# A change to a kernel

A Trainium2 kernel in raw Bass. Each change is traced through the code before it is run; then its result is given, and at the end why.

## The inputs

From the reference program:

~~~python
D_MODEL = 2048
BATCH = 1
SEQ = 256
DEPTH = 1
DEC_BATCH = 8
DEC_SEQ = 1
PAST_LEN = 2048
PAGE_SIZE = 128
HEAD_DIM = 128
MIX_WIDTH = D_MODEL
NSA_WIDTH = MIX_WIDTH // 2
GDN_WIDTH = MIX_WIDTH - NSA_WIDTH
NSA_HEADS = NSA_WIDTH // HEAD_DIM
NSA_KV_HEADS = max(1, NSA_HEADS // 4)
NSA_GROUP = NSA_HEADS // NSA_KV_HEADS
KV_WIDTH = NSA_KV_HEADS * HEAD_DIM
CMP_BLOCK = 32
SEL_BLOCK = 64
CMP_PER_SEL = SEL_BLOCK // CMP_BLOCK
SEL_TOPN = 16
WINDOW = 512
NSA_Q_BLOCK = 64
CMP_HIDDEN = HEAD_DIM
GDN_HEADS = GDN_WIDTH // HEAD_DIM
CONV_WIDTH = 4
GDN_CHUNK = 64
PEER_HEADS = 8
PEER_NKEYS = 128
PEER_N_EXPERTS = PEER_NKEYS * PEER_NKEYS
PEER_QDIM = 256
PEER_TOPK = 16
PEER_BLOCK = 128
NORM_EPS = 1e-6
NEG_INF = -1e30
FORCE_SCORE = 1e4
IN_SPLITS = (NSA_WIDTH, 2 * KV_WIDTH, 2 * KV_WIDTH, 2 * KV_WIDTH, 3 * NSA_HEADS,
             3 * GDN_WIDTH, GDN_WIDTH, GDN_HEADS, GDN_HEADS)
IN_COLS = sum(IN_SPLITS)
kernel_name = 'hybrid_nsa_gdn_peer_adaln_step'
~~~

The reference program's inputs, by name, type and shape:

~~~text
x_prompt: float32 [1, 256, 2048]
x_sample: float32 [8, 1, 2048]
cache_cmp_kv: float32 [1, 160, 128, 2, 2, 128]
cache_sel_kv: float32 [1, 160, 128, 2, 2, 128]
state_win_kv: float32 [1, 8, 512, 2, 2, 128]
state_conv: float32 [1, 8, 3, 3072]
state_gdn: float32 [1, 8, 8, 128, 128]
page_table: int32 [8, 16]
c_prompt: float32 [1, 2048]
c_sample: float32 [8, 2048]
w_ada: float32 [1, 2048, 12288]
b_ada: float32 [1, 12288]
norm_mix: float32 [1, 2048]
norm_ffn: float32 [1, 2048]
w_in: float32 [1, 2048, 6696]
cmp_pe: float32 [1, 2, 32, 128]
cmp_w1: float32 [1, 2, 32, 128, 128]
cmp_b1: float32 [1, 2, 128]
cmp_w2: float32 [1, 2, 128, 128]
conv_w: float32 [1, 4, 3072]
gdn_a_log: float32 [1, 8]
gdn_dt_bias: float32 [1, 8]
gdn_norm: float32 [1, 128]
w_out: float32 [1, 2048, 2048]
peer_wq: float32 [1, 2048, 2048]
peer_keys: float32 [1, 2, 128, 128]
peer_u: float32 [1, 16384, 2048]
peer_v: float32 [1, 16384, 2048]
final_norm: float32 [2048]
~~~

## The kernel

This version passes the check below. Parts that the changes do not touch are left out, as marked.

~~~python
from contextlib import ExitStack
import numpy as np
import concourse.bass as bass
from concourse import mybir
from concourse.alu_op_type import AluOpType as ALU
F32 = mybir.dt.float32
I32 = mybir.dt.int32
U32 = mybir.dt.uint32
ACT = mybir.ActivationFunctionType
AX = mybir.AxisListType.X
P = 128
D = 2048
KD = D // P
# ... lines 14 to 16 left out
TC = T + NB
# ... lines 18 to 37 left out
B_Q, B_CK, B_CV, B_SK, B_SV, B_WK, B_WV, B_GQ, B_GK, B_GV, B_Z, NBLK = 0, 8, 10, 12, 14, 16, 18, 20, 28, 36, 44, 52
# ... lines 39 to 44 left out
SLOT = 4096
RING = 4
# ... lines 47 to 63 left out
LATE = """
# ... lines 65 to 67 left out
    pt_part dve_steps item_used samp_consts ranked samp_ready scmp_mm samp_top
# ... lines 69 to 76 left out
    rest_in0 rest_in1 rest_moved rest_sum rest_used third_T third_moved third_square
    third_squares third_sum
""".split()
def layer_program(nc, io, outs):
    ctx = ExitStack()
    with ctx:
        sb = lambda name, shape, dt=F32: ctx.enter_context(nc.sbuf_tensor("sb_" + name, shape, dt))
        made = {}
        def sem(name):
            if name not in made:
                made[name] = sem(CLEARED[LATE.index(name)]) if name in LATE else ctx.enter_context(nc.semaphore(name))
            return made[name]
        ring = sb("ring", [P, RING, SLOT])
        xT = sb("xT", [P, KD * TC])
        hT = sb("hT", [P, KD * TC])
        pT = sb("pT", [P, NBLK * TC])
# ... lines 93 to 112 left out
        xT3, hT3, pT3 = v3(xT, 0, KD, TC), v3(hT, 0, KD, TC), v3(pT, 0, NBLK, TC)
# ... lines 114 to 131 left out
        w1 = pT[:, 0:2 * SLOT]
# ... lines 133 to 139 left out
        bias_rows = pT[:, 2 * SLOT:2 * SLOT + 2 * HD]
        full = [sem(f"slot_full{j}") for j in range(RING)]
# ... lines 142 to 144 left out
        def step(eng, s, ins, by=1):
# ... lines 146 to 148 left out
        def mark(s, ins, by=1):
# ... lines 150 to 156 left out
        USERS.update({in_seq(m): ("proj_sum", 8 + 2 * m + 2) for m in range(IN_ITEMS + QKV_ITEMS)})
        seq_full = lambda i: 16 * (i // RING + 1)
        ada_banks = lambda g: (2, 3) if g in (0, 2) else (4, 5)
        def bank(i):
            return ps[:, i, :]
        def slot_free(sp, i):
            if i >= RING:
                used, count = USERS[i - RING]
                sp.wait_ge(sem(used), count)
        def load_ada(sp, n):
# ... lines 167 to 169 left out
            sp.dma_start(ring[:, i % RING, :].rearrange("p (k n) -> p k n", k=4),
                         io["w_ada"][0].rearrange("(k p) n -> p k n", p=P)[:, 4 * kq:4 * kq + 4, 1024 * g:1024 * g + 1024]).then_inc(full[i % RING], 16)
        def pe_ada(pe, n):
            g, kq = divmod(n, 4)
            i = ada_seq(n)
            pe.wait_ge(full[i % RING], seq_full(i))
            if kq == 0 and g >= 2:
                pe.wait_ge(sem("modrow_moved"), 2 * (g - 1) if g < 4 else 2 * g)
            w = ring[:, i % RING, :].rearrange("p (k n) -> p k n", k=4)
# ... lines 179 to 200 left out
        def sp_mods(sp):
            sp.dma_start(pagesb[:], io["page_table"].rearrange("(a b) c -> a (b c)", a=1)).then_inc(sem("pages_in"), 16)
            for n in range(ADA_FIRST):
                load_ada(sp, n)
        def act_setup(act):
            act.dma_start(prow[0:96, 0:P], io["b_ada"][0].rearrange("(a p) -> a p", p=P)).then_inc(sem("params_in"), 16)
            act.dma_start(prow[0:96, P:2 * P], io["conv_w"][0].rearrange("i (a p) -> (i a) p", p=P)).then_inc(sem("params_in"), 16)
            for i, name in enumerate(("norm_mix", "norm_ffn")):
                act.dma_start(prow[16 * i:16 * i + 16, 2 * P:3 * P], io[name][0].rearrange("(a p) -> a p", p=P)).then_inc(sem("params_in"), 16)
            act.dma_start(prow[32:48, 2 * P:3 * P], io["final_norm"].rearrange("(a p) -> a p", p=P)).then_inc(sem("params_in"), 16)
            act.dma_start(prow[48:49, 2 * P:3 * P], io["gdn_norm"]).then_inc(sem("params_in"), 16)
            act.dma_start(prow[49:51, 2 * P:3 * P], io["cmp_b1"][0]).then_inc(sem("params_in"), 16)
            act.dma_start(prow[51:115, 2 * P:3 * P], io["cmp_pe"][0].rearrange("s l d -> (s l) d")).then_inc(sem("params_in"), 16)
            act.dma_start(crow[0:1, :], io["c_prompt"]).then_inc(sem("cond_in"), 16)
            act.dma_start(crow[1:9, :], io["c_sample"]).then_inc(sem("cond_in"), 16)
            xp = io["x_prompt"][0].rearrange("(t p) d -> t p d", p=P)
            act.dma_start(xrow, xp[0]).then_inc(sem("x_in"), 16)
            act.dma_start(xrow2, xp[1]).then_inc(sem("x2_in"), 16)
            act.dma_start(xrow_s, io["x_sample"].rearrange("b t d -> (b t) d")).then_inc(sem("xs_in"), 16)
            for s in range(2):
                act.dma_start(w1[:, s * SLOT:(s + 1) * SLOT].rearrange("p (l e) -> p l e", e=HD),
                              io["cmp_w1"][0, s].rearrange("l d e -> d l e")).then_inc(sem("w1_in"), 16)
# ... lines 223 to 280 left out
        def pe_mods(pe):
# ... lines 282 to 291 left out
            for q in range(4):
                pe_norm(pe, 1, q, hT3)
# ... lines 294 to 333 left out
        full_base = [192] * RING
# ... lines 335 to 339 left out
        def act_norm(act, n, squares, x_ready, m_shift, bk=0):
# ... lines 341 to 345 left out
            for k in range(KD):
                act.wait_ge(sem("h_scaled"), KD * (n - 1) + k + 1)
                act.activation(hT3[:, k, 0:T], hT3[:, k, 0:T], ACT.Identity, bias=mod3[:, m_shift + k, 0:1]).then_inc(sem("h_prompt"), 1)
# ... lines 349 to 354 left out
        def dve_norm(dve, n, normT, m_shift, m_scale):
# ... lines 356 to 360 left out
            step(dve, c, dve.tensor_tensor(hT3[:, :, T:TC], xT3[:, :, T:TC], rstd[:, T:TC].unsqueeze(1).to_broadcast([P, KD, NB]), ALU.mult))
            step(dve, c, dve.tensor_tensor(hT3[:, :, T:TC], hT3[:, :, T:TC], scl3[:, :, 1:9], ALU.mult))
            dve.tensor_tensor(hT3[:, :, T:TC], hT3[:, :, T:TC], mod3[:, m_shift:m_shift + KD, 1:9], ALU.add).then_inc(sem("h_sample"), 1)
            for k in range(KD):
                dve.scalar_tensor_tensor(hT3[:, k, 0:T], xT3[:, k, 0:T], scl3[:, k, 0:1], rstd[:, 0:T], ALU.mult, ALU.mult
# ... lines 366 to 370 left out
        def item_src(w, first):
            return w.rearrange("(k p) n -> p k n", p=P)[:, :, bass.ds(first, 256)]
        def pe_item(pe, slot, full_n, n, rhs3):
            pe.wait_ge(full[slot], full_n)
            for c in range(2):
                pe.wait_ge(sem("proj_moved"), n + (c + 1))
                for k in range(KD):
                    mm = pe.matmul(bank(c)[:, 0:TC], ring[:, slot, k * 256 + c * P:k * 256 + (c + 1) * P], rhs3[:, k, :],
                                   start=k == 0, stop=k == KD - 1)
                mm.then_inc(sem("proj_sum"), 1)
        def pe_project(pe, G0, n0, items, rhs3, base=full_base):
            item = lambda slot, full_n, n: pe_item(pe, slot, full_n, n, rhs3)
            rounds = items // RING
            with pe.Fori(0, rounds) as i:
                for j in range(RING):
                    G = G0 + j
                    item(G % RING, i * 16 + (base[G % RING] + 16 * (G // RING + 1)), i * 8 + (n0 + 2 * j))
            for m in range(rounds * RING, items):
                G = G0 + m
                item(G % RING, base[G % RING] + 16 * (G // RING + 1), n0 + 2 * m)
        w_in = io["w_in"][0]
        G_IN, G_QKV = 0, 16
        G_NEXT = 26
        def load_in(sp, m):
# ... lines 395 to 397 left out
            sp.dma_start(ring[:, i % RING, :].rearrange("p (k n) -> p k n", k=KD), item_src(w_in, first)).then_inc(full[i % RING], 16)
# ... lines 399 to 409 left out
        def act_in(act):
            act_norm(act, 1, hT3, lambda a, q: a.wait_ge(sem("x_moved"), 12), M_SH1)
# ... lines 412 to 417 left out
        def pe_in(pe):
            pe.sem_inc(sem("proj_sum"), 8)
            pe.wait_ge(sem("wsm_in"), 32)
            for k in range(KD):
                h_ready(pe, 1, k)
                mm = pe.matmul(bank(2)[0:40, 0:TC], wsm[:, k * 40:(k + 1) * 40], hT3[:, k, :], start=k == 0, stop=k == KD - 1)
            mm.then_inc(sem("gates_fm"), 1)
            for m in range(IN_ITEMS):
                i = in_seq(m)
                pe_item(pe, i % RING, seq_full(i), 2 * m, hT3)
# ... lines 428 to 437 left out
            pe_project(pe, G_QKV, 32, 10, hT3)
        def dve_in(dve):
# ... lines 440 to 444 left out
            for m in range(IN_ITEMS):
                for half in range(2):
                    dve.wait_ge(sem("proj_sum"), 8 + 2 * m + half + 1)
# ... lines 448 to 463 left out
        mix3 = hT3
# ... lines 465 to 479 left out
        def sp_delta(sp):
            sp.wait_ge(sem("proj_sum"), 8 + 52)
            for i in range(2):
                j = (G_NEXT + i) % RING
                sp.dma_start(ring[:, j, :].rearrange("p (a e) -> p a e", e=HD),
                             io["state_gdn"][0, 4 * i:4 * i + 4].rearrange("b h d e -> d (b h) e")).then_inc(full[j], 16)
        def act_early(act):
            act.wait_ge(sem("x_moved"), 12)
            act.wait_ge(sem("mod_part"), 1)
            act.dma_start(srows, io["state_conv"][0].rearrange("b i c -> (b i) c")).then_inc(sem("state_in"), 16)
            act.dma_start(decay_in[:, 0:8], io["gdn_a_log"].to_broadcast([P, 8])).then_inc(sem("decay_in"), 16)
            act.dma_start(decay_in[:, 8:16], io["gdn_dt_bias"].to_broadcast([P, 8])).then_inc(sem("decay_in"), 16)
# ... lines 492 to 530 left out
        def act_conv(act):
# ... lines 532 to 538 left out
            for n in range(20):
                act.wait_ge(sem("proj_sum"), 8 + 32 + n + 1)
# ... lines 541 to 551 left out
        def act_delta_gates(act):
            act.wait_ge(sem("conv_silu"), 24)
            act.wait_ge(sem("csilu"), 1)
            act.wait_ge(sem("proj_sum"), 8 + 52)
            for q in range(4):
                act.activation(hT3[:, 4 * q:4 * q + 4, :], qkv3[:, 4 * q:4 * q + 4, :], ACT.Square).then_inc(sem("qk_squares"), 1)
# ... lines 558 to 566 left out
        def pe_delta_norm(pe):
            for b in range(16):
                if b % 4 == 0:
                    pe.wait_ge(sem("qk_squares"), b // 4 + 1)
                mm = pe.matmul(bank(0)[0:16, 0:TC], unit16[:, b, :], hT3[:, b, :], start=b == 0, stop=b == 15)
# ... lines 572 to 786 left out
        def pool_delta(pool):
# ... lines 788 to 790 left out
            pool.dma_start(outs["conv_s"][0, :, 0:2], io["state_conv"][0, :, 1:3]).then_inc(sem("conv_copied"), 16)
# ... lines 792 to 805 left out
        state_slot = [(G_NEXT + i) % RING for i in range(2)]
        def dve_step(dve):
# ... lines 808 to 834 left out
            for q in range(17):
# ... lines 836 to 840 left out
                if q >= 1:
# ... lines 842 to 844 left out
                    s = ring[:, state_slot[g // 8], (g % 8) * 512:(g % 8 + 1) * 512]
# ... lines 846 to 855 left out
        def pe_step(pe):
# ... lines 857 to 861 left out
            for p in range(64):
                if p % 32 == 0:
                    pe.wait_ge(full[state_slot[p // 32]], full_base[state_slot[p // 32]] + 16 * ((G_NEXT + p // 32) // RING + 1))
                g, t4 = p % 4, p // 4
                mm = pe.matmul(bank(4 + t4 // 4)[32 * g:32 * g + 32, (t4 % 4) * P:(t4 % 4 + 1) * P], W(2 * p, 32),
                               ring[:, state_slot[p // 32], (p % 32) * P:(p % 32 + 1) * P], start=True, stop=True)
# ... lines 868 to 893 left out
        def act_step(act):
# ... lines 895 to 902 left out
            for p in range(32, 64):
                s = ring[:, state_slot[1], (p - 32) * P:(p - 31) * P]
# ... lines 905 to 910 left out
        def pool_step(pool):
            pool.wait_ge(sem("step_ks"), 1)
            pool.wait_ge(sem("egb_ready"), 1)
            s = ring[:, state_slot[0], :].rearrange("p (a e) -> p a e", e=HD)
            pool.tensor_tensor(s, s, B2(egb[:, 0:32], HD), ALU.mult).then_inc(sem("decayed"), 1)
            for i in range(2):
                pool.wait_ge(sem("outer_added"), 8 * (i + 1))
                pool.dma_start(outs["gdn_s"][0, 4 * i:4 * i + 4].rearrange("b h d e -> d (b h) e"),
                               ring[:, state_slot[i], :].rearrange("p (a e) -> p a e", e=HD)).then_inc(sem("states_out"), 16)
# ... lines 920 to 935 left out
        def old(n):
            r = pT[:, dead[0]:dead[0] + n]
# ... lines 938 to 949 left out
        def full_at(eng, G):
            eng.wait_ge(full[G % RING], full_base[G % RING] + 16 * (G // RING + 1))
# ... lines 952 to 963 left out
        def pool_att(pool):
            for b in range(NB):
                pool.dma_start(outs["win_s"][0, b, 0:WIN - 1].rearrange("(a w) s h d -> a (w s h d)", a=7),
                               io["state_win_kv"][0, b, 1:WIN].rearrange("(a w) s h d -> a (w s h d)", a=7)).then_inc(sem("win_copied"), 16)
# ... lines 968 to 976 left out
        def sp_w1(sp):
            for s in range(2):
                sp.wait_ge(sem("proj_sum"), 8 + 52)
                sp.dma_start(ring[:, (G_W1 + s) % RING, :].rearrange("p (l e) -> p l e", e=HD),
                             io["cmp_w1"][0, s].rearrange("l d e -> d l e")).then_inc(full[(G_W1 + s) % RING], 16)
        def sp_w2(sp):
            sp.wait_ge(sem("delta_mixed"), 1)
            sp.dma_start(w2b.rearrange("p (s d) -> p s d", s=2), io["cmp_w2"][0].rearrange("s e d -> e s d")).then_inc(sem("w2b_in"), 16)
        def pe_kv(pe):
# ... lines 986 to 997 left out
            for s in range(2):
                full_at(pe, G_W1 + s)
                for l4 in range(CMP // 4):
                    for g in range(4):
                        l = 4 * l4 + g
                        mm = pe.matmul(bank(4)[32 * g:32 * g + 16, s * P:(s + 1) * P], cmpk[:, (s * CMP + l) * 16:(s * CMP + l + 1) * 16],
                                       ring[:, (G_W1 + s) % RING, l * HD:(l + 1) * HD], start=l4 == 0, stop=l4 == CMP // 4 - 1)
# ... lines 1005 to 1120 left out
                dve.wait_ge(sem("o_mm_att"), i + 1)
                dve.tensor_copy(mix3[:, h, col(t)], bank(7)[:, 0:P]).then_inc(sem("o_moved"), 1)
            tops(0)
            tops(1)
            for i in range(N_ATT):
                t, h = divmod(i, HEADS)
                nk = P * (t + 1)
                s, total = score[i % 3], stat[1][i % 3]
                dve.wait_ge(sem("exp_done"), 3 * (i + 1))
                step(dve, c, dve.reciprocal(total, total))
                step(dve, c, dve.tensor_tensor(total, total, gates[:, t * 24 + 3 * h:t * 24 + 3 * h + 3], ALU.mult))
                two = s[:, 0:2 * nk].rearrange("p (a k) -> p a k", a=2)
                dve.tensor_tensor(two, two, B2(total[:, 1:3], nk), ALU.mult)
                dve.scalar_tensor_tensor(s[:, 512:520], s[:, 512:520], total[:, 0:1], cseen3[:, t, :], ALU.mult, ALU.mult).then_inc(sem("p_ready"), 1)
                if i + 2 < N_ATT:
                    tops(i + 2)
                if i >= 1:
                    move(i - 1)
            move(N_ATT - 1)
        def sp_states_stored(sp):
            sp.wait_ge(sem("states_out"), 32)
            sp.sem_inc(sem("states_done"), 1)
        ssel, swin, scmp = work[0:ROWS, 0:PAST + 1], work[0:ROWS, 2112:2112 + WIN + 1], work[0:ROWS, 2628:2692]
        gsel, gselT, sel_b = work[0:ROWS, 2692:2708], work[0:16, 2708:2772], work[0:NB, 2772:2836]
        sel_bh = [work[0:NB, 2836:2900], work[0:NB, 2900:2964]]
        headmask, gatesel = work[0:ROWS, 2964:2972], work[0:ROWS, 2972:2996]
        KT = v3(work, 4608, 4, 512)
        PTc = work[0:NC, 6656:6720]
        ndiag = [work[0:ROWS, 6720:6784], work[0:ROWS, 6784:6848]]
        vnew = [work[0:ROWS, 6848:6976], work[0:ROWS, 6976:7104]]
        qpad, wdist, endist = pT[:, 0:PAIRS * 68], pT[0:ROWS, 1088:1600], pT[0:ROWS, 1600:1664]
        tri = pT[0:PAIRS, 1664:1664 + NSEL * NSEL].rearrange("p (a b) -> p a b", b=NSEL)
        third_slot = pT[:, 2816:2816 + D]
        beats = work[0:PAIRS, 0:NSEL * NSEL].rearrange("p (a b) -> p a b", b=NSEL)
        sdist3, PTs3, PTw3 = pT3[0:ROWS, 20:36, 0:P], pT3[:, 20:36, 0:96], pT3[:, 36:40, 0:96]
        unfold = [pT3[:, 40 + h, 0:96] for h in range(KVH)]
        pvs = [pT3[:, 42 + 2 * i:44 + 2 * i, 0:P] for i in range(2)]
        pvw = v3(work, 4608, 2 * NB, P)
        nslope, sgate = cols("nslope", 1)[0:ROWS], cols("sgate", 3)[0:ROWS]
        stop_, stotal = cols("stop", 3)[0:ROWS], cols("stotal", 3)[0:ROWS]
        s33, rank1, rank2 = (cols(n, NSEL)[0:PAIRS] for n in ("s33", "rank1", "rank2"))
        sbias = cols("sbias", NSEL)[0:ROWS]
        new_k = cols("new_k", 4 * NB)
        new_q = v3(unit16.rearrange("p a b -> p (a b)"), P, HEADS, NB)
        mix_s = params[:, 0:KD * NB + 24]
        mix_s3 = v3(mix_s, 0, KD, NB)
        G_OUT = G_NEXT + 4
# ... lines 1168 to 1175 stand in the diff
        paged = lambda i: 4 <= i < 20 or 24 <= i < N_HALVES
        half_count = lambda i: sum(128 if paged(k) else 16 for k in range(i % 3, i + 1, 3))
        ACT_PAGES = (1, 3, 5, 7)
        def half_free(eng, i):
            if i >= 3:
                eng.wait_ge(sem("item_used"), i - 2)
        def page_of(i, pp):
            if i < 20:
                q, pair_ = divmod(i - 4, 4)
                return (2 * pair_ + pp // 4) * PAGES + 4 * q + pp % 4
            return (i - 24) // 2 * PAGES + (i % 2) * 8 + pp
        def load_pages(eng, i, pages):
            half_free(eng, i)
            for pp in pages:
                page = eng.value_load(pagesb[0:1, page_of(i, pp):page_of(i, pp) + 1], min_val=0, max_val=NPHYS - 1)
                eng.dma_start(half_slot[i % 3][:, pp * 256:(pp + 1) * 256],
                              io["cache_sel_kv"][0, bass.ds(page, 1), :, 0 if i < 20 else 1].rearrange("a t h d -> (a t) (h d)")
                              ).then_inc(half_in[i % 3], 16)
        def sp_samp(sp):
            win = io["state_win_kv"][0].rearrange("b (t p) s h d -> p (b t) s (h d)", p=P)
            sp.wait_ge(sem("rest_used"), 2 * KD)
            sp.wait_ge(sem("keyscore_mm"), 2 * HEADS)
            for i in range(N_HALVES):
                if paged(i):
                    load_pages(sp, i, [pp for pp in range(8) if pp not in ACT_PAGES])
                else:
                    half_free(sp, i)
                    sp.dma_start(half_slot[i % 3].rearrange("p (a c) -> p a c", c=256),
                                 win[:, 8 * (i % 20):8 * (i % 20) + 8, 0 if i < 20 else 1]).then_inc(half_in[i % 3], 16)
            for k in range(N_THIRD):
                i = N_HALVES + k
                half_free(sp, i)
                sp.dma_start(half_slot[i % 3], io["w_out" if k < KD else "peer_wq"][0, (k % KD) * P:(k % KD + 1) * P, :]).then_inc(half_in[i % 3], 16)
        def pool_samp(pool):
            c = sem("samp_consts")
            step(pool, c, pool.iota(nslope.bitcast(I32), [[0, 1]], base=0, channel_multiplier=1))
            pool.wait_ge(sem("o_mm_att"), N_ATT)
            pool.wait_ge(sem("kv_out"), 96)
            step(pool, c, pool.memset(sel_bh[0], 0.0))
            step(pool, c, pool.memset(sel_bh[1], 0.0))
        def pool_samp_late(pool):
            c = sem("samp_consts")
            pool.wait_ge(sem("y_out"), 16)
            pool.wait_ge(sem("qpad_ready"), 1)
            step(pool, c, pool.iota(wdist, [[-1, WIN]], base=WIN, channel_multiplier=0, allow_small_or_imprecise_dtypes=True))
            step(pool, c, pool.memset(wdist[:, 0:1], FAR))
            step(pool, c, pool.iota(endist, [[-CMP, NC]], base=PAST - (CMP - 1), channel_multiplier=0, allow_small_or_imprecise_dtypes=True))
# ... lines 1223 to 1226 left out
        def dve_samp_consts(dve):
# ... lines 1228 to 1247 left out
            dve.tensor_copy(mix_s3[:, 8:16, :], mix3[:, 8:16, T:TC]).then_inc(sem("samp_ready"), 1)
# ... lines 1249 to 1505 left out
            for half_ in range(2):
                pe.wait_ge(sem("h_ready_s" if half_ else "samp_mixed"), 1)
                for k in range(KD):
                    i = N_HALVES + KD * half_ + k
                    half_here(pe, i)
                    for q in range(4):
                        mm = pe.matmul(bank(2)[32 * q:32 * q + 32, :], mix_s[:, 8 * k:8 * k + 32], half_slot[i % 3][:, 512 * q:512 * q + 512],
                                       start=k == 0, stop=k == KD - 1)
                    mm.then_inc(sem("item_used"), 1)
                    if k == KD - 1:
                        pe.wait_ge(sem("item_used"), i + 1)
                        pe.sem_inc(sem("third_sum"), 1)
                    yield
                pe.wait_ge(sem("third_moved"), half_ + 1)
                for i in range(4):
                    mm = pe.transpose(bank(3)[:, i * P:(i + 1) * P], third_rows[:, i * P:(i + 1) * P], ident[:])
                mm.then_inc(sem("third_T"), 1)
                yield
                if half_ == 0:
                    pe.wait_ge(sem("third_squares"), 1)
                    pe.matmul(bank(7)[:, 0:NB], ones[:], square_s, start=True, stop=True).then_inc(sem("third_square"), 1)
                    yield
            pe.wait_ge(sem("qp_ready"), 1)
            for half in range(2):
                for h in range(HEADS):
                    mm = pe.matmul(bank(5)[0:ROWS, half * P:(half + 1) * P], qp[:, (half * HEADS + h) * 64:(half * HEADS + h + 1) * 64],
                                   keysT[half][:], start=h == 0, stop=h == HEADS - 1)
            mm.then_inc(sem("keyscore_mm"), 1)
            yield
            for n in range(16, 28):
                rows_T(pe, n)
                if n % 4 == 3:
                    yield
            pe.wait_ge(sem("own_ready"), 1)
            pe.wait_ge(sem("rows_out"), len(quads))
            for q in range(4):
                if q >= 2:
                    pe.wait_ge(sem("h2_wide"), q - 1)
                pe.matmul(bank(2 + q % 2), own_row, h2s[:, 512 * q:512 * q + 512], start=True, stop=True).then_inc(sem("h2_spread"), 1)
            yield
            pe.wait_ge(sem("found_ready"), 1)
            for i in range(2):
                mm = pe.matmul(bank(5)[:, 256 + i * HEADS:256 + (i + 1) * HEADS], slot_rows[:, i].rearrange("p b k -> p (b k)"), own_head, start=True, stop=True)
            mm.then_inc(sem("experts_T"), 1)
        norm_at = {2: (0, P, v3(work, 512, KD, P), work[:, 0:144], work[:, 144:272], 2),
                   3: (P, P, v3(work, 4608, KD, P), work[:, 6656:6800], work[:, 6800:6928], 5)}
# ... lines 1552 to 1558 stand in the diff
            for q in quarters:
                act.wait_ge(sem("x1_ready"), 4 * (n - 2) + q + 1)
                act.activation(squares[:, 4 * q:4 * q + 4, :], xT3[:, 4 * q:4 * q + 4, lo:lo + w], ACT.Square).then_inc(sem("squares"), 1)
        def norm_shift(act, n):
            lo, w, squares, scl_, rstd_, bk = norm_at[n]
            act.wait_ge(sem("square_sum"), n)
            act.activation(rstd_, bank(bk)[:, 0:w], ACT.Sqrt, bias=eps_col, scale=1.0 / D).then_inc(sem("root"), 1)
            for k in range(KD):
                act.wait_ge(sem("h_scaled"), KD * (n - 1) + k + 1)
                act.activation(hT3[:, k, lo:lo + P], hT3[:, k, lo:lo + P], ACT.Identity, bias=mod3[:, M_SH2 + k, 0:1]).then_inc(sem("h_prompt"), 1)
        def norm_sum(pe, n, q):
            lo, w, squares, scl_, rstd_, bk = norm_at[n]
            pe.wait_ge(sem("squares"), 4 * (n - 1) + q + 1)
            for k in range(4 * q, 4 * q + 4):
                mm = pe.matmul(bank(bk)[:, 0:w], ones[:], squares[:, k, :], start=k == 0, stop=k == KD - 1)
            if q == 3:
                mm.then_inc(sem("square_sum"), 1)
        def norm_scale(dve, n):
            c = sem("norm_steps")
            lo, w, squares, scl_, rstd_, bk = norm_at[n]
            s3 = v3(scl_, 0, KD, 9)
            step(dve, c, dve.scalar_tensor_tensor(s3, mod3[:, M_SC2:M_SC2 + KD, :], 1.0, norm2T.unsqueeze(2).to_broadcast([P, KD, 9]), ALU.add, ALU.mult))
            dve.wait_ge(sem("root"), n)
            step(dve, c, dve.reciprocal(rstd_, rstd_))
            for k in range(KD):
                dve.scalar_tensor_tensor(hT3[:, k, lo:lo + P], xT3[:, k, lo:lo + P], s3[:, k, 0:1], rstd_[:, 0:P], ALU.mult, ALU.mult
                                         ).then_inc(sem("h_scaled"), 1)
        def sp_out(sp):
            for m in range(8):
                if m in (2, 3):
                    sp.wait_ge(sem("hpart_sum"), 1)
                elif m >= 4:
# ... lines 1591 to 1598 stand in the diff
                if m >= 4:
                    sp.wait_ge(sem("rest_used"), m - 3)
                elif m < 2:
                    sp.wait_ge(sem("page_T"), CMP_PAGES)
                else:
                    sp.wait_ge(sem("hid_sum"), 2 * NB)
                if m < KD:
                    sp.dma_start(rest_slot[m % 4], io["w_out"][0, m * P:(m + 1) * P, :]).then_inc(rest_in[m % 4], 16)
                else:
                    half, k2 = divmod(m - KD, KD // 2)
                    sp.dma_start(rest_slot[m % 4].rearrange("p (k n) -> p k n", k=2), wq_[:, 2 * k2:2 * k2 + 2, 1024 * half:1024 * half + 1024]
                                 ).then_inc(rest_in[m % 4], 16)
        def pe_out(pe):
            pe.wait_ge(sem("o_moved"), N_ATT)
            for m in range(8):
                pe.wait_ge(full[wo_slot(m)], wo_full(m))
                for c in range(2):
                    pe.wait_ge(sem("proj_moved"), 52 + 2 * m + c + 1)
                    for k in range(KD):
                        mm = pe.matmul(bank(c)[:, 0:P], ring[:, wo_slot(m), k * 256 + c * P:k * 256 + (c + 1) * P], mix3[:, k, 0:P],
                                       start=k == 0, stop=k == KD - 1)
                    mm.then_inc(sem("proj_sum"), 1)
                if m == 1:
                    pe.wait_ge(sem("keys_in"), 16)
                    for i in range(2):
                        mm = pe.transpose(bank(7)[:, i * P:(i + 1) * P], keyrow[:, i, :], ident[:])
                    mm.then_inc(sem("keys_T"), 1)
                if m in (3, 5, 7):
                    norm_sum(pe, 2, (m - 3) // 2)
            norm_sum(pe, 2, 3)
        def dve_out(dve):
            for k in range(KD):
                dve.wait_ge(sem("proj_sum"), 8 + 52 + k + 1)
                dve.scalar_tensor_tensor(xT3[:, k, 0:P], bank(k % 2)[:, 0:P], mod3[:, M_G1 + k, 0:1], xT3[:, k, 0:P], ALU.mult, ALU.add
                                         ).then_inc(sem("proj_moved"), 1)
                if k % 4 == 3:
                    dve.wait_ge(sem("proj_moved"), 2 + 52 + k + 1)
                    dve.sem_inc(sem("x1_ready"), 1)
            norm_scale(dve, 2)
        def act_out(act):
            act.wait_ge(sem("o_mm_att"), N_ATT)
            act.dma_start(keyrow, io["peer_keys"][0].rearrange("a k d -> k a d")).then_inc(sem("keys_in"), 16)
            act.wait_ge(sem("keys_T"), 1)
            for half in range(2):
                mv = act.activation(keysT[half][:], bank(7)[:, half * P:(half + 1) * P], ACT.Copy)
            mv.then_inc(sem("keys_ready"), 1)
# ... lines 1645 to 1648 left out
        h2w = pT[:, 0:D]
        h2s, g2s, x1s = cvR[0:NB, :], work[0:NB, 2600:2600 + D], work[0:NB, 4700:4700 + D]
        g2B, fnB = hT[:, 0:D], hT[:, D:2 * D]
        third_rows, square_s, rstd_s = pT[:, 2176:2688], pT[:, 2688:2696], pT[:, 2696:2704]
        third_new, third_sq = v3(pT, 2048, KD, NB), v3(pT, 4864, KD, NB)
        scl_s = v3(pT, 4992, KD, NB)
# ... lines 1655 to 1666 left out
        qT = lambda h, half: pT[:, 4096 + P * (2 * (h % 4) + half):4096 + P * (2 * (h % 4) + half) + P]
        qT0 = lambda h, half: work[:, 4992 + 256 * (h % 2) + P * half:4992 + 256 * (h % 2) + P * half + P]
        own_row = pT[0:NB, 5120:5120 + P]
        qp = pT[:, 0:2 * 512 + 64]
# ... lines 1671 to 1685 left out
        quads = [(hT3, 0, q, h2r[0]) for q in range(4)] + [(xT3, 0, q, x1r[0]) for q in range(4)]
        quads += [(hT3, 1, q, h2r[1]) for q in range(4)] + [(xT3, 1, q, x1r[1]) for q in range(4)]
# ... lines 1688 to 1692 left out
            if n >= 2:
                pe.wait_ge(sem("rows_out"), n - 1)
            for i in range(4):
                mm = pe.transpose(bank(6 + n % 2)[0:r, i * P:(i + 1) * P], src[:, 4 * q + i, lo:lo + r], ident[:])
            mm.then_inc(sem("rows_mm"), 1)
        def rows_moved(act, n):
            src, t, q, dst = quads[n]
            r = P if t is not None else NB
            act.wait_ge(sem("rows_mm"), n + 1)
            act.activation(dst[:, 4 * q:4 * q + 4, :], R3(bank(6 + n % 2))[0:r], ACT.Copy).then_inc(sem("rows_out"), 1)
        SEQ = (0, 1, NT)
        place = SEQ.index
        ENTRIES = [("u", 0, n) for n in range(SLOTS)] + [("v", 0, n) for n in range(P)]
        ENTRIES += [("u", 1, n) for n in range(SLOTS)] + [("v", 1, n) for n in range(P)]
        ENTRIES += [("u", NT, h) for h in range(HEADS)] + [("v", NT, h) for h in range(HEADS)]
        E_OF = {x: e for e, x in enumerate(ENTRIES)}
        NBUF = 6
        rbuf = [ring[:, j // 2, (j % 2) * D:(j % 2 + 1) * D] for j in range(NBUF)]
        row_in = [sem(f"row_in{j}") for j in range(NBUF)]
        done_of = lambda e: sum(x[0] == ENTRIES[e][0] for x in ENTRIES[:e + 1])
        def rows_at(kind, t, n):
            e = E_OF[kind, t, n]
            return rbuf[e % NBUF], row_in[e % NBUF], 16 * (e // NBUF + 1)
        GROUPS = [(0, 0), (0, 1), (0, 2), (0, 3), (1, 0), (1, 1), (1, 2), (1, 3), (NT, 0)]
        G_OF = {x: g for g, x in enumerate(GROUPS)}
        orow = lambda t: h2r[t] if t < NT else R3(cvR[0:NB, :])
        wcol = lambda G, j: xT3[:, 8 * (G % 2) + j // 4, 32 * (j % 4):32 * (j % 4) + 32]
        def pe_scores(pe, t, h):
            i = HEADS * t + h
            if t == 0:
                pe.wait_ge(sem("proj_moved"), 2 + 68 + 2 * h + 2)
            else:
                pe.wait_ge(sem("rest_moved"), 4 + h // 2 + 1)
            if i >= 2:
                pe.wait_ge(sem("keyscores"), i - 1)
            out = bank(2 + 2 * (h % 2)) if t == 0 else bank(5 - h % 2)
            for half in range(2):
                mm = pe.matmul(out[:, half * P:(half + 1) * P], (qT0 if t == 0 else qT)(h, half), keysT[half][:], start=True, stop=True)
            mm.then_inc(sem("keyscore_mm"), 1)
        def act_scores(act, t, h):
            i = HEADS * t + h
            act.wait_ge(sem("keyscore_mm"), i + 1)
            if i >= 2:
                act.wait_ge(sem("halves_done"), i - 1)
            out = bank(2 + 2 * (h % 2)) if t == 0 else bank(5 - h % 2)
            act.activation(ks0[h % 2], v3(out, 0, 2, P), ACT.Copy).then_inc(sem("keyscores"), 1)
# ... lines 1739 to 1751 stand in the diff
                        pe_scores(pe, 0, h - 1)
                    if h < 4:
                        rows_T(pe, 2 * h + c)
            pe_scores(pe, 0, HEADS - 1)
        def act_queries(act):
            for h in range(HEADS):
                for c in range(2):
                    act.wait_ge(sem("proj_sum"), 8 + 68 + 2 * h + c + 1)
                    act.activation(qT0(h, c), bank(c)[:, 0:P], ACT.Copy).then_inc(sem("proj_moved"), 1)
                    if c == 0 and h:
                        act_scores(act, 0, h - 1)
                    if h < 4:
                        rows_moved(act, 2 * h + c)
            act_scores(act, 0, HEADS - 1)
        def act_exp(act, t):
            act.wait_ge(sem("top_diff"), t + 1)
            b = bestv[t] if t < NT else bestv[NT][0:ROWS]
            act.activation(b, b, ACT.Exp).then_inc(sem("best_exp"), 1)
        def dve_head(dve, r, t, h, src):
            c = sem("dve_steps")
            def top16(chains):
                for lo in (0, 8):
                    for v, i_, s in chains:
                        mark(c, dve.max(out=v[:, lo:lo + 8], in_=s))
                    dve.wait_ge(c, n_static[c])
                    for v, i_, s in chains:
                        mark(c, dve.max_index(out=U32v(i_[:, lo:lo + 8]), in_max=v[:, lo:lo + 8], in_values=s))
                    dve.wait_ge(c, n_static[c])
                    if lo == 0:
                        for v, i_, s in chains:
                            mark(c, dve.match_replace(out=s, in_to_replace=v[:, 0:8], in_values=s, imm_value=LOWEST))
                        dve.wait_ge(c, n_static[c])
            top16([(topv[0:r, half], topi[t][0:r, 2 * h + half], src[half]) for half in range(2)])
            if t < NT:
                dve.sem_inc(sem("halves_done"), 1)
            mark(c, dve.tensor_copy(topf[0:r], U32v(topi[t][0:r, 2 * h:2 * h + 2])))
            step(dve, c, dve.tensor_tensor(cand[0:r], B2(topv[0:r, 0], TOPK), B1(topv[0:r, 1], TOPK), ALU.add))
            top16([(bestv[t][0:r, h], bestj[t][0:r, h], cand[0:r].rearrange("p a b -> p (a b)"))])
            ji = I32v(bestj[t][0:r, h])
            mark(c, dve.tensor_scalar(I32v(ints[0:r, 0]), ji, 4, None, ALU.logical_shift_right))
            step(dve, c, dve.tensor_scalar(I32v(ints[0:r, 1]), ji, 15, None, ALU.bitwise_and))
            step(dve, c, dve.tensor_copy(halves[0:r], I32v(ints[0:r])))
            for half in range(2):
                mark(c, dve.tensor_tensor(pick[half][0:r], B2(halves[0:r, half], TOPK), B1(iota16[0:r], TOPK), ALU.is_equal))
            dve.wait_ge(c, n_static[c])
            for half in range(2):
# ... lines 1798 to 1948 left out
        def act_rest(act):
# ... lines 1950 to 1955 left out
            for m in range(KD):
# ... lines 1957 to 1959 left out
                if k2 == KD // 2 - 1:
                    for j in range(2):
                        act.wait_ge(sem("rest_sum"), 4 + 2 * half + j + 1)
                        act.activation(R3(pT[:, 4096 + 512 * j:4608 + 512 * j]), R3(bank(rest_bank[2 * half + j])), ACT.Copy).then_inc(sem("rest_moved"), 1)
# ... lines 1964 to 1980 left out
        def pe_rest(pe):
            for k in range(KD):
                pe.wait_ge(rest_in[k % 4], rest_base[k % 4] + 16 * (k // 4 + 1))
# ... lines 1984 to 1999 left out
            for m in range(KD):
                half, k2 = divmod(m, KD // 2)
                i = KD + m
                pe.wait_ge(rest_in[i % 4], rest_base[i % 4] + 16 * (i // 4 + 1))
# ... lines 2004 to 2007 left out
                    else:
                        pe.wait_ge(sem("rows_out"), 16)
                    for bk in banks:
                        pe.matmul(bank(bk), cvR[NC:NC + 1, 0:P], cvR[NC:NC + 1, 0:512], start=True, stop=False)
                for j in range(2):
                    k = 2 * k2 + j
                    if half == 0:
                        pe.wait_ge(sem("h_prompt"), 2 * KD + k + 1)
                    for b in range(8):
                        mm = pe.matmul(bank(banks[b // 4])[:, (b % 4) * P:(b % 4 + 1) * P], rest_slot[i % 4][:, 1024 * j + b * P:1024 * j + (b + 1) * P],
                                       hT3[:, k, P:T], start=False, stop=k == KD - 1 and b % 4 == 3)
                        if k == KD - 1 and b == 3:
                            mm.then_inc(sem("rest_sum"), 1)
                mm.then_inc(sem("rest_used"), 1)
                if k2 == KD // 2 - 1:
                    pe.wait_ge(sem("rest_used"), i + 1)
                    pe.sem_inc(sem("rest_sum"), 1)
                if half == 0:
                    if k2 < 4:
                        pe.wait_ge(sem("h_prompt"), 2 * KD + 4 * k2 + 4)
                    rows_T(pe, 8 + k2)
                elif k2 < 4:
                    pe_scores(pe, 1, k2)
                yield
            for h in range(4, HEADS):
                pe_scores(pe, 1, h)
                yield
            for q in range(8):
                pe.wait_ge(sem("spread_diag"), 4 * q + 4)
                if q >= 2:
                    pe.wait_ge(sem("spread"), q - 1)
                for i in range(4):
                    mm = pe.matmul(bank(6 + q % 2)[:, i * P:(i + 1) * P], ones[:], diag[:, i, :], start=True, stop=True)
                mm.then_inc(sem("spread_mm"), 1)
                yield
            pe.wait_ge(sem("keyscores"), 2 * HEADS)
            pe_ids(pe, 1)
        XTs = [pT3[:, 20:52, P:2 * P], v3(pT, 0, CMP, P)]
        XTw = [XTs[0].rearrange("p l (h n) -> p h n l", h=KVH), pT[:, 0:SLOT].rearrange("p (l h n) -> p h n l", h=KVH, n=NC)]
        w1_places = [v3(pT, SLOT, 9, P), hT3[:, :, 0:P], v3(work, 4608, 20, P), v3(work, D, 4, P), v3(work, 0, 15, P)]
        w1_at = [place_[:, j, :] for place_ in w1_places for j in range(place_.shape[1])]
        w1_parts = []
        for n_, place_ in enumerate(w1_places):
            l0 = sum(p_.shape[1] for p_ in w1_places[:n_])
            for s_ in range(2):
                a, z = max(l0, CMP * s_), min(l0 + place_.shape[1], CMP * s_ + CMP)
                if a < z:
# ... lines 2055 to 2061 stand in the diff
            page = eng.value_load(pagesb[0:1, n:n + 1], min_val=0, max_val=NPHYS - 1)
            eng.dma_start(cmp_slot[i % RING][:, pp * 512:(pp + 1) * 512],
                          io["cache_cmp_kv"][0, bass.ds(page, 1)].rearrange("a t s h d -> (a t) (s h d)")).then_inc(full[i % RING], 16)
        def sp_cmp(sp):
            sp.wait_ge(sem("pages_in"), 16)
            sp.wait_ge(sem("samp_ready"), 1)
            sp.wait_ge(sem("proj_sum"), 8 + 84)
            sp.wait_ge(sem("rows_out"), 8)
            sp.wait_ge(sem("keyscore_mm"), HEADS)
            for n in range(4):
                load_cmp(sp, n)
            for n_, (to, s, l0, l1) in enumerate(w1_parts):
                if n_ == len(w1_parts) - 1:
                    sp.wait_ge(sem("work_clear"), 1)
                sp.dma_start(to, io["cmp_w1"][0, s, l0:l1].rearrange("l d e -> d l e")).then_inc(sem("w1_back"), 16)
                if n_ == 1:
                    for n in range(4, 8):
                        load_cmp(sp, n)
                    sp.dma_start(w2.rearrange("p (s d) -> p s d", s=2), io["cmp_w2"][0].rearrange("s e d -> e s d")).then_inc(sem("w1_back"), 16)
            for i in range(4, CMP_PAGES // 2):
                sp.wait_ge(sem("page_T"), 2 * i - 6)
                load_cmp(sp, 2 * i)
        def pe_cmp(pe):
            def page_turn(n):
                i, pp = divmod(n, 2)
                if pp == 0:
                    pe.wait_ge(full[i % RING], cmp_base[i % RING] + 32 * (i // RING + 1))
                if n >= 2:
                    pe.wait_ge(sem("page_moved"), n - 1)
                for c in range(4):
                    mm = pe.transpose(bank(n % 2)[:, c * P:(c + 1) * P], cmp_slot[i % RING][:, pp * 512 + c * P:pp * 512 + (c + 1) * P], ident[:])
                mm.then_inc(sem("page_T"), 1)
            def hidden(b):
                if b == 0:
                    pe.wait_ge(sem("w1_back"), 16 * (len(w1_parts) + 1))
                pe.wait_ge(sem("page_moved"), PAGES * (b + 1))
                for s in range(2):
                    if b:
                        pe.wait_ge(sem("hid_ready"), 2 * b - 1 + s)
                    for l in range(CMP):
                        mm = pe.matmul(bank(2 + s)[:, 0:P], w1_at[s * CMP + l], XTs[s][:, l, :], start=l == 0, stop=l == CMP - 1)
                    mm.then_inc(sem("hid_sum"), 1)
            def compressed(b):
                if b:
                    pe.wait_ge(sem("cmp_moved"), b)
                pe.wait_ge(sem("hid_ready"), 2 * b + 2)
                pe.matmul(bank(6)[:, 0:P], w2[:, 0:HD], hid[0], start=True, stop=True)
# ... lines 2109 to 2121 left out
        def act_cmp(act):
# ... lines 2123 to 2132 left out
            act.wait_ge(sem("samp_ready"), 1)
# ... lines 2134 to 2281 left out
        def pool_gather(pool):
            pool.wait_ge(sem("proj_sum"), 8 + 68)
            for e, (kind, t, n) in enumerate(ENTRIES):
                if e == 4:
                    pool.wait_ge(sem("proj_sum"), 8 + 84)
# ... lines 2287 to 2308 left out
                pool.indirect_dma_start(rbuf[e % NBUF], None, io["peer_u" if kind == "u" else "peer_v"][0], bass.IndirectOffsetOnAxis(index, 0)
# ... lines 2310 to 2359 left out
_INS = ["x_prompt", "x_sample", "cache_cmp_kv", "cache_sel_kv", "state_win_kv", "state_conv",
# ... lines 2361 to 2363 left out
        "peer_wq", "peer_keys", "peer_u", "peer_v", "final_norm"]
# ... lines 2365 to 2378 left out
def kernel(**inputs):
# ... lines 2380 to 2382 left out
    arrays, io, outs = {}, {}, {}
    for name in _INS:
        a = np.ascontiguousarray(inputs[name])
        arrays[f"in_{name}_dram"] = a
        io[name] = nc.dram_tensor(f"in_{name}_dram", a.shape, mybir.dt.from_np(a.dtype), kind="ExternalInput").ap()
    for name, shape in _OUTS:
        outs[name] = nc.dram_tensor(f"out_{name}_dram", shape, F32, kind="ExternalOutput").ap()
    layer_program(nc, io, outs)
    r = run_bass_kernel_spmd(nc, [arrays], core_ids=[0])
    return tuple(r.results[0][f"out_{name}_dram"] for name, _ in _OUTS)
~~~

## The check

Each version is built for the chip and then run in the instruction-level simulator with its race detector on. The run must end, and the outputs must be finite and agree with the reference within bounds. A version can fail by a data race, a semaphore race, a deadlock, NaN or inf, wrong values, a read of memory that it has not written, or a refusal by the build. The simulator fills memory that was never written with NaN and refuses most reads of bytes that still belong to an earlier tile. The race detector takes semaphore waits and drains, with what follows from them, as order. Queue order serves between TensorE's matmuls and transposes, except in the row-tile case below; on another engine it does not order a compute instruction's write after an earlier compute instruction's read, whatever the distance. It also counts as data races, when nothing orders them, two engines on one PSUM bank and 32-partition quadrant, reads included; two matmuls from different row tiles of one tiling mode into one bank and quadrant; and two Pool instructions in which different Q7 cores both read or both write the same 16 partitions, the cores being counted from each operand's start partition. A wait on an engine's compute instruction covers its earlier compute instructions. Most reads of SBUF or PSUM bytes last written under another tensor's name are refused, padding included.

## Change 1, to the kernel above

~~~diff
--- before.py
+++ after.py
@@ -1168,8 +1168,9 @@
         items_before = lambda j: full_base[j] + 16 * len(range(j, G_OUT, RING))
         wo_slot = lambda m: (G_OUT + m) % RING
         wo_full = lambda m: items_before(wo_slot(m)) + 16 * (m // RING + 1)
-        wq_slot = lambda h: (G_OUT + h % 2) % RING
-        wq_full = lambda h: items_before(wq_slot(h)) + 32 + 16 * (h // 2 + 1)
+        wq_tile = [ring[:, 2, :], ring[:, 3, :], pT[:, 0:SLOT]]
+        wq_sem = [full[2], full[3], sem("rest_in0")]
+        wq_full = lambda h: (items_before(2) + 32, items_before(3) + 32, 0)[h % 3] + 16 * (h // 3 + 1)
         half_slot = [ring[:, 3, 0:D], ring[:, 3, D:2 * D], third_slot]
         half_in = [sem(f"half_in{j}") for j in range(3)]
         N_HALVES, N_THIRD = 40, 2 * KD
@@ -1552,7 +1553,7 @@
         keyrow, keysT = v3(work, 4608, 2, P), [upto, above]
         rest_slot = [ring[:, 3, 0:D], ring[:, 3, D:2 * D], pT[:, 0:D], pT[:, D:2 * D]]
         rest_in = [sem("rest_in0"), sem("rest_in1"), full[0], full[1]]
-        rest_base = [0, 0, items_before(0) + 32 + 512, items_before(1) + 32 + 512]
+        rest_base = [32, 0, items_before(0) + 32 + 512, items_before(1) + 32 + 512]
         rest_bank = (2, 3, 6, 7)
         def norm_squares(act, n, quarters=range(4)):
             lo, w, squares, scl_, rstd_, bk = norm_at[n]
@@ -1591,8 +1592,11 @@
                     sp.wait_ge(sem("proj_sum"), 8 + 52 + 2 * (m - 3))
                 sp.dma_start(ring[:, wo_slot(m), :].rearrange("p (k n) -> p k n", k=KD), item_src(io["w_out"][0], 256 * m)).then_inc(full[wo_slot(m)], 16)
             for h in range(HEADS):
-                sp.wait_ge(sem("proj_sum"), 8 + 52 + 2 * (4 + h + 1) if h < 2 else 8 + 68 + 2 * (h - 1))
-                sp.dma_start(ring[:, wq_slot(h), :].rearrange("p (k n) -> p k n", k=KD), item_src(io["peer_wq"][0], 256 * h)).then_inc(full[wq_slot(h)], 16)
+                if h == 2:
+                    sp.wait_ge(sem("samp_ready"), 1)
+                else:
+                    sp.wait_ge(sem("proj_sum"), 8 + 52 + 2 * (4 + h + 1) if h < 2 else 8 + 68 + 2 * (h - 2))
+                sp.dma_start(wq_tile[h % 3].rearrange("p (k n) -> p k n", k=KD), item_src(io["peer_wq"][0], 256 * h)).then_inc(wq_sem[h % 3], 16)
         def sp_rest(sp):
             wq_ = io["peer_wq"][0].rearrange("(k p) n -> p k n", p=P)
             for m in range(2 * KD):
@@ -1739,13 +1743,13 @@
         def pe_queries(pe):
             pe.wait_ge(sem("keys_ready"), 1)
             for h in range(HEADS):
-                pe.wait_ge(full[wq_slot(h)], wq_full(h))
+                pe.wait_ge(wq_sem[h % 3], wq_full(h))
                 for c in range(2):
                     pe.wait_ge(sem("proj_moved"), 68 + 2 * h + c + 1)
                     for k in range(KD):
                         if h == 0 and c == 0:
                             pe.wait_ge(sem("h_prompt"), KD + k + 1)
-                        mm = pe.matmul(bank(c)[:, 0:P], ring[:, wq_slot(h), k * 256 + c * P:k * 256 + (c + 1) * P], hT3[:, k, 0:P],
+                        mm = pe.matmul(bank(c)[:, 0:P], wq_tile[h % 3][:, k * 256 + c * P:k * 256 + (c + 1) * P], hT3[:, k, 0:P],
                                        start=k == 0, stop=k == KD - 1)
                     mm.then_inc(sem("proj_sum"), 1)
                     if c == 0 and h:
@@ -2055,7 +2059,7 @@
                     w1_parts.append((place_[:, a - l0:z - l0, :], s_, a - CMP * s_, z - CMP * s_))
         hid, w2 = [levels[:, 0:P], levels[:, P:2 * P]], levels[:, 2 * P:2 * P + 2 * HD]
         cmp_slot = [ring[:, 3, 1024 * j:1024 * j + 1024] for j in range(RING)]
-        cmp_base = [items_before(j) + 32 + (64 if j >= 2 else 0) for j in range(RING)]
+        cmp_base = [items_before(j) + 32 + (0, 0, 48, 48)[j] for j in range(RING)]
         CMP_PAGES = NB * PAGES
         def load_cmp(eng, n):
             i, pp = divmod(n, 2)
~~~

### Trace

1. Hunks in order.
 - 1168: `wq_slot` goes. `wq_tile` gives three places: ring slot 2, ring slot 3 and `pT[:, 0:SLOT]`. `wq_sem` gives `full[2]`, `full[3]` and `rest_in0`. `wq_full` has a new formula.
 - 1552: `rest_base[0]` goes from 0 to 32.
 - 1591: the query weight loads rotate over three tiles. h=2 waits on `samp_ready`; the waits for h>=3 move from `2 * (h - 1)` to `2 * (h - 2)`.
 - 1739: PE waits on and reads the rotating tile.
 - 2055: `cmp_base` uses 48 for slots 2 and 3 instead of 64.

2. Ring state on entry. `G_OUT = G_NEXT + 4` is 30. `wo_slot(m)` gives 2,3,0,1,2,3,0,1, so each slot takes two `w_out` loads, which is the +32. `items_before(2)` counts 2,6,...,26, seven items; the `w_out` loads follow it. Query loads on slot 2 are h=0,3,6 and on slot 3 h=1,4,7, three each. On the `pT` tile they are h=2,5.

3. Do the PE thresholds match?
 - h=0: `items_before(2)+32+16`, the first query load there. h=3: +32. h=6: +48.
 - h=1,4,7: the same on slot 3.
 - h=2: `0 + 16*(0+1)` = 16 on `rest_in0`. h=5: 32.
 Each wait asks for exactly the full completion of its own load.

4. Are two loads ever in flight on one semaphore? The Trainium skill's DMA page says increments of two in-flight DMAs on one semaphore can mix, so each reload must follow consumption.
 - h=0 waits `8+52+2*5` = 70: `w_out` item m=4, the last user of slot 2, is complete.
 - h=1 waits 72: m=5 is complete, the last user of slot 3.
 - h=3 waits `8+68+2` = 78: both matmul chains of h=0 are complete.
 - h=4 waits 80 (h=1 done), h=5 waits 82 (h=2 done), h=6 waits 84 (h=3 done), h=7 waits 86 (h=4 done).
 PE passes `wq_full(h)` before it produces those counts, so the old load has landed and been read. Tile reuse and counts both close.

5. Later users of `full[2]` and `full[3]`. `load_cmp` increments `full[i % RING]`; PE waits `cmp_base + 32*(i//RING+1)`, two pages of 16 each. After the queries slots 2 and 3 hold `items_before+32+48`, and the new base is that value. Slots 0 and 1 keep +32. `rest_base[2:4]` use `full[0]` and `full[1]` at +32+512: 128 pages are 64 pairs, 16 per semaphore, 512. These are untouched by query loads.

6. Later users of `rest_in0`. The two loads leave 32. `sp_rest` m=0 adds 16, and `pe_rest` waits `rest_base[0]+16` = 48. Before it, SP waits `page_T` for all pages, and those loads come after `proj_sum` 8+84. The base 32 fits; m=4 waits 64.

7. Does `rest_in0` exist that early? It stands in `LATE`, so it is an alias of an earlier semaphore that is cleared. An increment before the clear would be lost or would race. The first new increment follows `sp.wait_ge(sem("samp_ready"), 1)`. `samp_ready` is itself in `LATE`, and its producer is the last line of `dve_samp_consts`. `CLEARED` and the clearing code are left out. A real `samp_ready` increment must follow the clear, so the increment of `rest_in0` is ordered behind it if both are cleared together.

8. Could SP's wait meet the stale value of the alias? SP reaches it after `proj_sum` 72, which PE reaches only after `o_moved` N_ATT, the end of prompt attention. The old first SP wait on `samp_ready` came in `sp_cmp` after `proj_sum` 88. Another LATE name, `samp_consts`, is stepped by Pool before `pool.wait_ge(sem("o_mm_att"), N_ATT)`, which hints at a clear before the attention ends. The ordering of that clear with SP is not printed, so this remains a residual risk.

9. Can h=2 deadlock on `samp_ready`? It would if DVE ran `dve_samp_consts` after work that needs query head 2. PE needs h=2 for head scores, and DVE's `dve_head` for t=0 consumes them. The order on DVE is left out. If it comes before the heads, even after `dve_out`, nothing circular arises: of the loads in `sp_out`, `dve_out` needs only the eight `w_out` loads, which SP issues before any query load.

10. Bytes of `pT[:, 0:4096]`: who still reads them? Blocks of 264 columns put 0 to 15 there: prompt and sample q, compressed k/v, selected k/v. Prompt attention is over: DVE's `move` waits on `o_mm_att`, and PE waits for all `o_moved` before `w_out`. Sample q and k have homes in `new_q` and `new_k`, outside `pT`; their copying is in the hidden part of the samp setup. Pool waits `kv_out` 96 before its samp memsets. Whether `samp_ready` implies that wait is not printed, though `samp_consts` steps follow it.

11. Who else writes or reads those columns during the queries? `qT0` and `norm_at` lie in `work`; `qT` starts at 4096. `qpad`, `wdist` and `endist` overlap, but the `wdist` and `endist` writes follow `y_out` and `qpad_ready`. `third_slot` is loaded after `rest_used`. `h2r[0]` and `x1r[0]`, written by `rows_moved` in this phase, have hidden places. The compressed phase fills `v3(pT, 0, CMP, P)`, the same 4096 columns, while the expert stage still needs those rows, so they should not lie there.

12. End of the tile's life. `XTs[1]` is first written from a page that `sp_cmp` loads only after `proj_sum` 8+84 = 92, which is all 52+16+16 outputs plus 8. Every PE read of the tile precedes that. `w1_places[0]` starts at SLOT, just past the tile. `pool_gather` enters `rbuf[4]` in ring slot 2 only after the same 92.

13. Operand check. `wq_tile[2]` is [128, 4096] F32, and `k n` with k=16 gives 256 columns. PE takes lhsT slices of 128 columns at `k*256 + c*P`, the last ending at 4096. It stays in range and under the name `pT`, written by DMA before the read. Banks 0 and 1 and `proj_moved` are unchanged.

14. Weighing. All printed counts, reuse guards and base corrections agree. The riskiest new access is the h=2 DMA into `pT[:, 0:SLOT]` on the aliased `rest_in0`; `sp.wait_ge(sem("samp_ready"), 1)` is the line that orders the write into those bytes. The remaining doubt lies in unprinted lines: the clear, the DVE order and late readers of `pT`. The forecast is that the version passes.

Verdict before the run: it passes the check (chance of passing: 73 in 100).

### Result

The version passed the check. It also gave the right result on a Trainium2 chip.

## Why change 1 passed

A near version failed with a semaphore race:

~~~text
SemaphoreRace: PE (I-13246) waits for semaphore $101 slot_full1 >= 352, which can be met by SP (I-227) (incremented it to 352) and also by SP (I-233) (incremented it to 368): on hardware the wait may pass after either.
~~~

From that version to this one:

~~~diff
--- before.py
+++ after.py
@@ -1170,6 +1170,6 @@
         wo_full = lambda m: items_before(wo_slot(m)) + 16 * (m // RING + 1)
         wq_tile = [ring[:, 2, :], ring[:, 3, :], pT[:, 0:SLOT]]
-        wq_sem = [2, 3, 1]
-        wq_full = lambda h: items_before(wq_sem[h % 3]) + 32 + 16 * (h // 3 + 1)
+        wq_sem = [full[2], full[3], sem("rest_in0")]
+        wq_full = lambda h: (items_before(2) + 32, items_before(3) + 32, 0)[h % 3] + 16 * (h // 3 + 1)
         half_slot = [ring[:, 3, 0:D], ring[:, 3, D:2 * D], third_slot]
         half_in = [sem(f"half_in{j}") for j in range(3)]
@@ -1554,5 +1554,5 @@
         rest_slot = [ring[:, 3, 0:D], ring[:, 3, D:2 * D], pT[:, 0:D], pT[:, D:2 * D]]
         rest_in = [sem("rest_in0"), sem("rest_in1"), full[0], full[1]]
-        rest_base = [0, 0, items_before(0) + 32 + 512, items_before(1) + 32 + 32 + 512]
+        rest_base = [32, 0, items_before(0) + 32 + 512, items_before(1) + 32 + 512]
         rest_bank = (2, 3, 6, 7)
         def norm_squares(act, n, quarters=range(4)):
@@ -1597,5 +1597,5 @@
                 else:
                     sp.wait_ge(sem("proj_sum"), 8 + 52 + 2 * (4 + h + 1) if h < 2 else 8 + 68 + 2 * (h - 2))
-                sp.dma_start(wq_tile[h % 3].rearrange("p (k n) -> p k n", k=KD), item_src(io["peer_wq"][0], 256 * h)).then_inc(full[wq_sem[h % 3]], 16)
+                sp.dma_start(wq_tile[h % 3].rearrange("p (k n) -> p k n", k=KD), item_src(io["peer_wq"][0], 256 * h)).then_inc(wq_sem[h % 3], 16)
         def sp_rest(sp):
             wq_ = io["peer_wq"][0].rearrange("(k p) n -> p k n", p=P)
@@ -1744,5 +1744,5 @@
             pe.wait_ge(sem("keys_ready"), 1)
             for h in range(HEADS):
-                pe.wait_ge(full[wq_sem[h % 3]], wq_full(h))
+                pe.wait_ge(wq_sem[h % 3], wq_full(h))
                 for c in range(2):
                     pe.wait_ge(sem("proj_moved"), 68 + 2 * h + c + 1)
@@ -2060,5 +2060,5 @@
         hid, w2 = [levels[:, 0:P], levels[:, P:2 * P]], levels[:, 2 * P:2 * P + 2 * HD]
         cmp_slot = [ring[:, 3, 1024 * j:1024 * j + 1024] for j in range(RING)]
-        cmp_base = [items_before(j) + 32 + (0, 32, 48, 48)[j] for j in range(RING)]
+        cmp_base = [items_before(j) + 32 + (0, 0, 48, 48)[j] for j in range(RING)]
         CMP_PAGES = NB * PAGES
         def load_cmp(eng, n):
~~~

The most fragile load is the one for h=2. It is gated only by `sp.wait_ge(sem("samp_ready"), 1)`, with SP already past the `proj_sum` 72 wait of h=1. That count proves `w_out` item 5 finished, not that PE has passed its wait for item 7.

The line that keeps this right is `wq_sem = [full[2], full[3], sem("rest_in0")]`: the h=2 load increments nothing that a pending `w_out` wait reads.

The near version put it on `full[1]`. There `items_before(1)` is 192 + 8*16 = 320, and `wo_full(7)` is 352. PE's wait for 352 is therefore the one for item 7. SP increments to 352 with that item's load, then to 368 with the h=2 load, the next one on `full[1]` (320 + 32 + 16), and the second is ordered neither after PE's wait nor after the first. This is the message's pair.

The rule comes from the message, and the Trainium skill's DMA page supports it: two DMAs in flight on one semaphore can fill each other's count.

On `rest_in0`, h=2 gives 16 and h=5 gives 32. h=5 is issued after `proj_sum` 82, past PE's wait for 16. `rest_base[0] = 32` then makes the first rest wait 48. The tile is last read by `proj_sum` 88, before the 92 that `sp_cmp` requires.

The trace in hindsight. The forecast was right. Step 4 decided it, with steps 3 and 6: each reload follows PE's wait on the earlier load, and `rest_in0` carries 32 into a base of 32. Step 4 did not spell out that item 7 may still be in flight when h=2 is issued, the case the near version broke. Steps 7 to 11 rested partly on left-out lines: the clear behind the `LATE` alias, the place of `dve_samp_consts` on DVE, copies out of `pT`, and the places of `h2r` and `x1r`. "so they should not lie there" in step 11 was a guess. The result settles these for the checker: no race, deadlock or stale read arose. The chip run gave the right result too.

To carry over. When a DMA load moves to another tile and semaphore, list every wait still pending on that semaphore and check that the new increment is ordered after each has passed or after the increments that it counts. If a separate semaphore is used instead, carry its added count into the bases of its later users.
